# A change to a kernel

A Trainium2 kernel in Tile. Each change is traced through the code before it is run; then its result is given, and at the end why.

## The inputs

From the reference program:

~~~python
D_MODEL = 2048
BATCH = 1
SEQ = 256
DEPTH = 1
N_MIXERS = 2
N_A_LAYERS = (DEPTH + N_MIXERS - 1) // N_MIXERS
N_B_LAYERS = DEPTH // N_MIXERS
HGRN_EXPAND = 128
HGRN_HEADS = D_MODEL // HGRN_EXPAND
HGRN_KEY_DIM = HGRN_HEADS * HGRN_EXPAND
HGRN_HEAD_V = D_MODEL // HGRN_HEADS
CHUNK = 64
CONV_WIDTH = 3
FFN_DIM = 5632
EPS = 1e-6
kernel_name = "bidir_hgrn2_shortconv_convffn_hybrid"
_drawn_inputs = setup_inputs
def setup_inputs(seed: int = 0) -> dict:
    key = jax.random.key(seed)
    ks = jax.random.split(key, 16)
    D, K, F = D_MODEL, HGRN_KEY_DIM, FFN_DIM
    nrm = lambda k, shape, scale: jax.random.normal(k, shape, jnp.float32) * scale
    return {
        "x": nrm(ks[0], (BATCH, SEQ, D), 1.0),
        "hgrn_w_in": nrm(ks[1], (N_A_LAYERS, D, 3 * K + 2 * D), D ** -0.5),
        "hgrn_w_out": nrm(ks[2], (N_A_LAYERS, D, D), D ** -0.5),
        "hgrn_gnorm": 1.0 + nrm(ks[3], (N_A_LAYERS, HGRN_HEAD_V), 0.02),
        "hgrn_lower_bounds": nrm(ks[4], (2, N_A_LAYERS, K), 1.0),
        "sconv_w_in": nrm(ks[5], (N_B_LAYERS, D, 3 * D), D ** -0.5),
        "sconv_w_conv": nrm(ks[6], (N_B_LAYERS, CONV_WIDTH, D), CONV_WIDTH ** -0.5),
        "sconv_w_out": nrm(ks[7], (N_B_LAYERS, D, D), D ** -0.5),
        "ffn_w_in": nrm(ks[8], (DEPTH, D, 2 * F), D ** -0.5),
        "ffn_w_conv": nrm(ks[9], (DEPTH, CONV_WIDTH, 2 * F), CONV_WIDTH ** -0.5),
        "ffn_w_out": nrm(ks[10], (DEPTH, F, D), F ** -0.5),
        "norm_pre_mix": 1.0 + nrm(ks[11], (DEPTH, D), 0.02),
        "norm_post_mix": 1.0 + nrm(ks[12], (DEPTH, D), 0.02),
        "norm_pre_ffn": 1.0 + nrm(ks[13], (DEPTH, D), 0.02),
        "norm_post_ffn": 1.0 + nrm(ks[14], (DEPTH, D), 0.02),
    }
def setup_inputs(seed=0):
    import zlib
    import numpy as np
    out = dict(_drawn_inputs(seed))
    spreads = {}
    factors = {'hgrn_gnorm': 3.392, 'norm_post_mix': 3.532, 'norm_pre_ffn': 3.352, 'norm_post_ffn': 4.829}
    for name, (base, spread) in spreads.items():
        noise = np.random.default_rng([zlib.crc32(name.encode()), seed]).standard_normal(out[name].shape)
        drawn = base * np.exp(spread * noise) if base else spread * noise
        out[name] = __import__('jax').numpy.asarray(drawn.astype(out[name].dtype))
    for name, factor in factors.items():
        out[name] = (out[name] * factor).astype(out[name].dtype)
    return out
~~~

## The kernel

This version passes the check below.

~~~python
from collections import deque
from contextlib import ExitStack
import numpy as np
import concourse.bass as bass
import concourse.tile as tile
from concourse import mybir
from concourse._compat import with_exitstack
from concourse.masks import make_identity
F32 = mybir.dt.float32
F32R = mybir.dt.float32r
U8 = mybir.dt.uint8
AF = mybir.ActivationFunctionType
ALU = mybir.AluOpType
AX = mybir.AxisListType
P = 128
T = 256
D = 2048
KT = D // P
NH = 16
HG = 4
NG = NH // HG
FF = 5632
FT = FF // P
NJ = FF // 512
EPS = 1e-6
NLEV = 7
LOOK = 3
WARM = 18
ORDER = [(s, g) for g in range(NG - 1) for s in "qfbgv"][:-1]
ORDER += [("q", NG - 1), ("f", NG - 1), ("b", NG - 1), ("v", NG - 2), ("g", NG - 1), ("v", NG - 1)]
C_PRE = 0
C_PREF = C_PRE + KT
C_GN = C_PREF + KT
C_LB = C_GN + 1
C_CW = C_LB + 2 * NH
C_END = C_CW + 3 * 2 * FT
@with_exitstack
def encoder_layer(
    ctx: ExitStack,
    tc: tile.TileContext,
    x: bass.AP,
    w_in: bass.AP,
    w_o: bass.AP,
    w_up: bass.AP,
    w_dn: bass.AP,
    par: bass.AP,
    post: bass.AP,
    masks: bass.AP,
    out: bass.AP,
):
    nc = tc.nc
    V, S, G = nc.vector, nc.scalar, nc.gpsimd
    def pool(stack, name, bufs=1, **kw):
        return stack.enter_context(tc.tile_pool(name=name, bufs=bufs, **kw))
    const = pool(ctx, "const")
    small = pool(ctx, "small")
    wraw = pool(ctx, "wraw", 3)
    wspl = pool(ctx, "wspl", 4)
    astack = ExitStack()
    acts = pool(astack, "acts", side="right")
    ps_g = pool(ctx, "ps_g", 4, space=bass.MemoryType.PSUM)
    ps_t = pool(ctx, "ps_t", 2, space=bass.MemoryType.PSUM)
    ps_s = pool(ctx, "ps_s", 2, space=bass.MemoryType.PSUM)
    def stile(n, name):
        return small.tile([P, n], F32, name=name, tag=name)
    prm = const.tile([P, C_END], F32, name="prm")
    ident = const.tile([P, P], F32, name="ident")
    mneg = const.tile([P, 2 * HG], F32, name="mneg")
    mk = const.tile([P, NLEV - 1, P], U8, name="mk")
    x_v = x.rearrange("(m p) d -> p m d", p=P)
    out_v = out.rearrange("(m p) d -> p m d", p=P)
    chunks = []
    chunks += [(w_in, 4 * "qfbvg".index(s) + g, 4) for s, g in ORDER]
    chunks += [(w_o, n, 4) for n in range(4)]
    C_UP = len(chunks)
    chunks += [(w_up, c, 4) for j in range(NJ) for c in (j, NJ + j)]
    chunks += [(w_dn, n, NJ) for n in range(4)]
    subs = [(ci, s) for ci, (_, _, nkg) in enumerate(chunks) for s in range(2 * nkg)]
    raws, parts = {}, {}
    at = {"prep": 0, "use": 0, "chunk": 0, "load": 0}
    soon, later, extra = deque(), deque(), []
    def step():
        if soon or later:
            (soon or later).popleft()()
    def load(pieces=1):
        ci, s = subs[at["load"]]
        wd, c, _ = chunks[ci]
        raw = wraw.tile([P, 4, 512], F32, name="raw", tag="raw")
        src = wd[c, s // 2].rearrange("p (k n) -> p k n", n=512)
        w = 4 // pieces
        raws[ci, s // 2] = raw
        at["load"] += 2
        for i in range(pieces):
            nc.sync.dma_start(raw[:, w * i : w * i + w], src[:, w * i : w * i + w])
            yield
    def prep(upto):
        while at["prep"] < min(upto, len(subs)):
            i = at["prep"]
            if at["load"] <= i:
                list(load())
            ci, s = subs[i]
            src = raws[ci, s // 2][:, 2 * (s % 2) : 2 * (s % 2) + 2, :]
            pl, sfx = (extra[0], str(s)) if ci == C_UP - 1 and s >= 2 * chunks[ci][2] - 4 else (wspl, "")
            hi = pl.tile([P, 2, 512], F32R, name="whi", tag="whi" + sfx)
            lo = pl.tile([P, 2, 512], F32R, name="wlo", tag="wlo" + sfx)
            for j in [slice(0, 1), slice(1, 2)] if i == 0 else [slice(0, 2)]:
                S.copy(hi[:, j], src[:, j])
                V.tensor_tensor(lo[:, j], src[:, j], hi[:, j].bitcast(F32), op=ALU.subtract)
            parts[ci, s] = (hi, lo)
            at["prep"] += 1
    def flush():
        while soon or later:
            step()
    def gemm(xh, xl, order="plain", need=None, pre=None, mid=None):
        ci = at["chunk"]
        at["chunk"] += 1
        nsub = 2 * chunks[ci][2]
        base = subs.index((ci, 0))
        both = lambda r: [(s, m) for s in r for m in range(2)]
        each = lambda r: [(s, m) for m in range(2) for s in r]
        if order == "plain":
            seq = both(range(nsub))
        elif order == "head":
            seq = each(range(4)) + both(range(4, nsub))
        else:
            seq = both(range(nsub - 4)) + each(range(nsub - 4, nsub))
        ps = [ps_g.tile([P, 512], F32, name="pg", tag="pg") for _ in range(2)]
        for s, m in seq:
            if s == need:
                flush()
            if pre and m == 0:
                pre(s)
            if order == "head" and s < 4:
                ahead = 4 + m * s
            elif order == "tail" and s >= nsub - 4 - LOOK:
                late = s - (nsub - 4)
                ahead = nsub + (min(0, 2 * late) if late < 0 else late + 1 if m == 0 else 4)
            else:
                ahead = s + (LOOK if ci else 1)
            prep(base + ahead)
            hi, lo = parts[ci, s]
            for j in range(2):
                k = 2 * s + j
                a, b = xh[:, k, m * P : (m + 1) * P], xl[:, k, m * P : (m + 1) * P]
                mm = nc.tensor.matmul(ps[m], a, hi[:, j, :], start=(k == 0), stop=False)
                if j == 0 and (order == "head" and s < 4 or order == "tail" and m == 1 and s >= nsub - 4):
                    tc.keep_in_program_order(mm)
                nc.tensor.matmul(ps[m], a, lo[:, j, :], start=False, stop=False)
                nc.tensor.matmul(ps[m], b, hi[:, j, :], start=False, stop=(k == 2 * nsub - 1))
            if m == 1 or order == "head" and s < 4:
                step()
            if mid and (s, m) == (nsub - 1, 0):
                mid(ps)
        return ps
    def rsqrt_mean(dst, ss, n):
        V.tensor_scalar(dst, ss, 1.0 / n, EPS, op0=ALU.mult, op1=ALU.add)
        G.tensor_tensor(dst, dst, mneg[:, : dst.shape[1]], op=ALU.pow)
    def two_tiles(dst_fn, srcs, after=None):
        def one(i):
            tp = ps_t.tile([P, 2, T], F32, name="tp", tag="tp")
            for j in range(2):
                for m in range(2):
                    c0 = (2 * i + j) * P
                    nc.tensor.transpose(tp[:, j, m * P : (m + 1) * P], srcs[m][:, c0 : c0 + P], ident)
            dst_fn(i, tp)
            if i == 1 and after:
                after()
        soon.extend([lambda: one(0), lambda: one(1)])
    xh = acts.tile([P, KT, T], F32R, name="xh", tag="ah")
    xl = acts.tile([P, KT, T], F32R, name="xl", tag="al")
    hstack = ExitStack()
    sstack = ExitStack()
    spool = pool(sstack, "start", side="right")
    xs = spool.tile([P, 2, D], F32, name="xs")
    mkf = spool.tile([P, NLEV - 1, P], F32, name="mkf")
    def load_x(a, b):
        nc.sync.dma_start(xs[:, :, a:b], x_v[:, :, a:b])
    nc.sync.dma_start(prm[:, :C_CW], par[:, :C_CW])
    load_x(0, 256)
    first = load(4)
    next(first), next(first)
    load_x(256, 512)
    list(first)
    load_x(512, 1024)
    list(load(2))
    load_x(1024, 1536)
    load_x(1536, 2048)
    make_identity(nc, ident)
    G.memset(mneg, -0.5)
    def load_rest():
        nc.sync.dma_start(prm[:, C_CW:], par[:, C_CW:])
        nc.sync.dma_start(mkf, masks.rearrange("p (l t) -> p l t", t=P))
        V.tensor_copy(mk, mkf)
    warm = ps_t.tile([P, 2, T], F32, name="tp", tag="tp")
    for i in range(WARM):
        nc.tensor.transpose(warm[:, 0, :P], ident, ident)
    lbr = prm[:, C_LB : C_LB + 2 * NH].rearrange("p (n l) -> p n l", l=1)
    lmx, lex, lsm = (spool.tile([P, 2 * NH], F32, name=n) for n in ("lmx", "lex", "lsm"))
    lb, lb1 = stile(2 * NH, "lb"), stile(2 * NH, "lb1")
    V.tensor_reduce(lmx, lbr, axis=AX.X, op=ALU.max)
    V.tensor_tensor(lex, lbr.rearrange("p n l -> p (n l)"), lmx, op=ALU.subtract)
    S.activation(lex, lex, AF.Exp)
    V.tensor_reduce(lsm, lex.rearrange("p (n l) -> p n l", l=1), axis=AX.X, op=ALU.add)
    V.reciprocal(lsm, lsm)
    V.tensor_tensor(lex, lex, lsm, op=ALU.mult)
    V.tensor_tensor(lb, lex, lex, op=ALU.subtract)
    V.tensor_scalar(lb1, lb, -1.0, 1.0, op0=ALU.mult, op1=ALU.add)
    def split_x(k2):
        tp = ps_t.tile([P, 2, T], F32, name="tp", tag="tp")
        for j in range(2):
            k = 2 * k2 + j
            for m in range(2):
                nc.tensor.transpose(tp[:, j, m * P : (m + 1) * P], xs[:, m, k * P : (k + 1) * P], ident)
        for j in range(2):
            k = 2 * k2 + j
            w1 = prm[:, C_PRE + k : C_PRE + k + 1]
            S.activation(xh[:, k, :], tp[:, j, :], AF.Copy, scale=w1)
        for j in range(2):
            k = 2 * k2 + j
            w1 = prm[:, C_PRE + k : C_PRE + k + 1]
            V.scalar_tensor_tensor(
                xl[:, k, :], tp[:, j, :], w1, xh[:, k, :].bitcast(F32), op0=ALU.mult, op1=ALU.subtract
            )
    ss1, rs1 = stile(8, "ss1"), stile(2, "rs1")
    def square_x(q):
        for m in range(2):
            jk = spool.tile([P, 512], F32, name="jk", tag="jk", bufs=2)
            i = 4 * m + q
            c = slice(q * 512, (q + 1) * 512)
            tc.keep_in_program_order(S.activation(jk, xs[:, m, c], AF.Square, accum_out=ss1[:, i : i + 1]))
    def mean_x():
        sx = stile(2, "sx")
        V.tensor_reduce(sx, ss1.rearrange("p (m q) -> p m q", q=4), axis=AX.X, op=ALU.add)
        rsqrt_mean(rs1, sx, D)
    nop = lambda: None
    split_x(0)
    split_x(1)
    ps0 = gemm(xh, xl, pre=lambda s: split_x(s + 2) if 2 * s + 4 < KT else None)
    soon.extend([lambda q=q: square_x(q) for q in range(4)] + [mean_x])
    ps1 = gemm(xh, xl)
    load_rest()
    sstack.close()
    opool = pool(hstack, "oacts", side="right")
    oh = opool.tile([P, KT, T], F32R, name="oh")
    ol = opool.tile([P, KT, T], F32R, name="ol")
    rstack = ExitStack()
    hp = pool(rstack, "hgrn")
    nat = pool(rstack, "nat", 2)
    nsub_h = 2 * HG
    def silu_nat(ps, m, dst):
        sg = nat.tile([P, 512], F32, name="sg", tag="sg")
        S.activation(sg, ps[m], AF.Sigmoid, scale=rs1[:, m : m + 1])
        V.scalar_tensor_tensor(dst, ps[m], rs1[:, m : m + 1], sg, op0=ALU.mult, op1=ALU.mult)
    st = {}
    def do_q(g):
        ps = gemm(xh, xl) if g else ps0
        qn = [nat.tile([P, 512], F32, name="qn", tag="qn") for _ in range(2)]
        for m in range(2):
            silu_nat(ps, m, qn[m])
        qT = hp.tile([P, HG, T], F32, name="qT", tag="qT")
        two_tiles(lambda i, tp: S.copy(qT[:, 2 * i : 2 * i + 2, :], tp), qn)
        st["q", g] = qT
    def do_f(g, d):
        ps = gemm(xh, xl) if g or d else ps1
        sn = [nat.tile([P, 512], F32, name="qn", tag="qn") for _ in range(2)]
        for m in range(2):
            S.activation(sn[m], ps[m], AF.Sigmoid, scale=rs1[:, m : m + 1])
        if d == 0:
            flush()
            st["f", g] = hp.tile([P, 2, HG, T], F32, name="f", tag="f")
            st["k", g] = hp.tile([P, 2, HG, T], F32, name="ks", tag="ks")
            st["d", g] = hp.tile([P, 2, HG, T], F32, name="qs", tag="qs")
        f, kk, qq = st["f", g][:, d], st["k", g][:, d], st["d", g][:, 1 - d]
        def put(i, tp):
            for j in range(2):
                h = 2 * i + j
                c = d * NH + g * HG + h
                V.tensor_scalar(
                    f[:, h, :], tp[:, j, :], lb1[:, c : c + 1], lb[:, c : c + 1], op0=ALU.mult, op1=ALU.add
                )
        def rest():
            V.tensor_scalar(kk, f, -1.0, 1.0, op0=ALU.mult, op1=ALU.add)
            V.tensor_tensor(qq, st["q", g], f, op=ALU.mult)
        two_tiles(put, sn, rest)
    def cut(t, off, dims):
        return bass.AP(t.tensor, t.offset + off, [list(t.ap[0])] + dims)
    def halves(t, m, c0=0, n=HG * T):
        return cut(t, c0, [[2 * m, n // (2 * m)], [HG * T + m, 2], [1, m]])
    def do_scores(g):
        q, ks, qs = st["q", g], st["k", g], st["d", g]
        Sd = hp.tile([P, nsub_h, P], F32, name="Sd", tag="Sd", bufs=2)
        So = [hp.tile([P, HG, P], F32, name="So", tag=f"So{d}", bufs=2) for d in range(2)]
        st["S", g] = (Sd, So)
        bp = [st["f", g]]
        kc = [None]
        def diag(i):
            if i == 0:
                kc[0] = hp.tile([P, HG, T], F32, name="kc", tag="kc")
                V.tensor_tensor(kc[0], ks[:, 0], ks[:, 1], op=ALU.add)
            sc = ps_s.tile([P, HG, P], F32, name="sc", tag="sc")
            for j in range(HG):
                h, b = (HG * i + j) // 2, (HG * i + j) % 2
                sl = slice(b * P, (b + 1) * P)
                nc.tensor.matmul(sc[:, j, :], kc[0][:, h, sl], q[:, h, sl], start=True, stop=True)
            V.tensor_tensor(
                Sd[:, HG * i : HG * i + HG, :], sc, ident[:, None, :].broadcast_to([P, HG, P]), op=ALU.mult
            )
            if i == 1:
                gather(1)
        def gather(m):
            kc[0] = hp.tile([P, HG, T], F32, name="kc", tag="kc")
            S.copy(kc[0].rearrange("p h (n two m) -> p (h n) two m", two=2, m=m), halves(ks, m))
        def level(lev):
            m = 1 << lev
            scs = []
            for i in range(2):
                sc = ps_s.tile([P, HG, P], F32, name="sc", tag="sc")
                for j in range(HG):
                    h, b = (HG * i + j) // 2, (HG * i + j) % 2
                    sl = slice(b * P, (b + 1) * P)
                    r = halves(qs, m, h * T + b * P, P)
                    nc.tensor.matmul(sc[:, j, :], kc[0][:, h, sl], r, start=True, stop=True)
                scs.append(sc)
            w = HG * T // m
            act = lambda t: cut(t, 0, [[HG * T + m, 2], [2 * m, w // 2], [1, m]])
            V.tensor_tensor(act(ks), act(ks), cut(bp[0], 1, [[w - 1, 2], [2, w // 2], [0, m]]), op=ALU.mult)
            if lev < NLEV - 1:
                gather(2 * m)
            V.tensor_tensor(act(qs), act(qs), cut(bp[0], w + 1, [[-(w + 1), 2], [2, w // 2], [0, m]]), op=ALU.mult)
            if lev < NLEV - 1:
                nbp = hp.tile([P, 2, w // 2], F32, name="bp", tag=f"bp{lev}")
                bv = cut(bp[0], 0, [[2, w], [1, 2]])
                V.tensor_tensor(nbp.rearrange("p d n -> p (d n)"), bv[:, :, 0], bv[:, :, 1], op=ALU.mult)
                bp[0] = nbp
            for i, sc in enumerate(scs):
                sd = Sd[:, HG * i : HG * i + HG, :]
                if lev == NLEV - 1:
                    S.copy(sd[:m, :, m:], sc[:m, :, m:])
                    S.copy(sd[m:, :, :m], sc[m:, :, :m])
                else:
                    V.copy_predicated(sd, mk[:, lev, None, :].broadcast_to([P, HG, P]), sc)
        def across(d):
            sc = ps_s.tile([P, HG, P], F32, name="sc", tag="sc")
            s0, t0 = d * P, (1 - d) * P
            for h in range(HG):
                nc.tensor.matmul(
                    sc[:, h, :], ks[:, d, h, s0 : s0 + P], qs[:, 1 - d, h, t0 : t0 + P], start=True, stop=True
                )
            S.copy(So[d], sc)
        later.extend([lambda: diag(0), lambda: diag(1)])
        later.extend([lambda lev=lev: level(lev) for lev in range(NLEV)])
        later.extend([lambda: across(0), lambda: across(1)])
    def do_g(g):
        ps = gemm(xh, xl)
        sg = [nat.tile([P, 512], F32, name="gg", tag=f"gg{m}", bufs=1) for m in range(2)]
        for m in range(2):
            silu_nat(ps, m, sg[m])
        st["g", g] = sg
    def do_v(g):
        ps = gemm(xh, xl)
        v = hp.tile([P, 2, 512], F32, name="v", tag="v")
        for m in range(2):
            S.activation(v[:, m, :], ps[m], AF.Copy, scale=rs1[:, m : m + 1])
        st["v", g] = v
    def do_o(g):
        (Sd, So), v, sg = st["S", g], st["v", g], st["g", g]
        og = []
        def one(b):
            o = ps_s.tile([P, HG, P], F32, name="sc", tag="sc")
            for h in range(HG):
                cs = slice(h * P, (h + 1) * P)
                nc.tensor.matmul(o[:, h, :], Sd[:, 2 * h + b, :], v[:, b, cs], start=True, stop=False)
                nc.tensor.matmul(o[:, h, :], So[1 - b][:, h, :], v[:, 1 - b, cs], start=False, stop=True)
            sso = small.tile([P, HG], F32, name="sso", tag="sso", bufs=2)
            sq = nat.tile([P, 512], F32, name="sg", tag="sg")
            for h in range(HG):
                S.activation(sq[:, h * P : (h + 1) * P], o[:, h, :], AF.Square, accum_out=sso[:, h : h + 1])
            ro = small.tile([P, HG], F32, name="ro", tag="ro", bufs=2)
            rsqrt_mean(ro, sso, P)
            t = nat.tile([P, 512], F32, name="og", tag="og")
            for h in range(HG):
                cs = slice(h * P, (h + 1) * P)
                V.scalar_tensor_tensor(t[:, cs], o[:, h, :], ro[:, h : h + 1], sg[b][:, cs], op0=ALU.mult, op1=ALU.mult)
            og.append(t)
        gn = prm[:, C_GN : C_GN + 1]
        def put(i, tp):
            sl = slice(g * HG + 2 * i, g * HG + 2 * i + 2)
            S.activation(oh[:, sl, :], tp, AF.Copy, scale=gn)
            V.scalar_tensor_tensor(ol[:, sl, :], tp, gn, oh[:, sl, :].bitcast(F32), op0=ALU.mult, op1=ALU.subtract)
        soon.extend([lambda: one(0), lambda: one(1)])
        two_tiles(put, og)
    for part, g in ORDER:
        if part == "q":
            do_q(g)
        elif part == "f":
            do_f(g, 0)
        elif part == "b":
            do_f(g, 1)
            do_scores(g)
        elif part == "g":
            do_g(g)
        else:
            do_v(g)
            do_o(g)
    ps0 = gemm(oh, ol, need=6)
    rstack.close()
    xpool = pool(ctx, "xpool")
    x2 = xpool.tile([P, 2, D], F32, name="x2")
    bstack = ExitStack()
    bpool = pool(bstack, "bpool", side="right")
    wp = bpool.tile([P, D], F32, name="wp")
    mw = bpool.tile([P, 2, D], F32, name="mw")
    nc.sync.dma_start(wp, post[0:1, :].broadcast_to([P, D]))
    nc.sync.dma_start(x2, x_v)
    def project(xh_, xl_, sfx, ps0, wp, mw, jp, done):
        ss = stile(8, "ss" + sfx)
        part = stile(2, "part" + sfx)
        rs = stile(2, "rs" + sfx)
        def take(n, m, ps):
            cs = slice(n * 512, (n + 1) * 512)
            jk = jp.tile([P, 512], F32, name="jk", tag="jk", bufs=2)
            i = 4 * m + n
            S.activation(jk, ps[m], AF.Square, accum_out=ss[:, i : i + 1])
            if n == 3:
                r = rs[:, m : m + 1]
                V.tensor_scalar(r, ss[:, i : i + 1], 1.0 / D, part[:, m : m + 1], op0=ALU.mult, op1=ALU.add)
                G.tensor_tensor(r, r, mneg[:, :1], op=ALU.pow)
            V.tensor_tensor(mw[:, m, cs], ps[m], wp[:, cs], op=ALU.mult)
            if n == 3:
                done(m, r)
        for n in range(4):
            if n < 3:
                ps = ps0 if n == 0 else gemm(xh_, xl_)
                take(n, 0, ps)
            else:
                V.tensor_reduce(part, ss.rearrange("p (m q) -> p m q", q=4)[:, :, :3], axis=AX.X, op=ALU.add)
                V.tensor_scalar(part, part, 1.0 / D, EPS, op0=ALU.mult, op1=ALU.add)
                ps = gemm(xh_, xl_, "tail", mid=lambda ps: take(3, 0, ps))
            take(n, 1, ps)
    h2h = acts.tile([P, KT, T], F32R, name="h2h", tag="ah")
    h2l = acts.tile([P, KT, T], F32R, name="h2l", tag="al")
    ss2, sx2, rs2 = stile(8, "ss2"), stile(2, "sx2"), stile(2, "rs2")
    def mix_done(m, rs):
        ms = slice(m * P, (m + 1) * P)
        def add(n):
            cs = slice(n * 512, (n + 1) * 512)
            V.scalar_tensor_tensor(x2[:, m, cs], mw[:, m, cs], rs, x2[:, m, cs], op0=ALU.mult, op1=ALU.add)
        def split(n):
            if n < 3:
                add(n + 1)
            tp = ps_t.tile([P, 4, P], F32, name="tp", tag="tp")
            for j in range(4):
                nc.tensor.transpose(tp[:, j, :], x2[:, m, n * 512 + j * P : n * 512 + (j + 1) * P], ident)
            for j in range(4):
                k = 4 * n + j
                w1 = prm[:, C_PREF + k : C_PREF + k + 1]
                S.activation(h2h[:, k, ms], tp[:, j, :], AF.Copy, scale=w1)
            for j in range(4):
                k = 4 * n + j
                w1 = prm[:, C_PREF + k : C_PREF + k + 1]
                V.scalar_tensor_tensor(
                    h2l[:, k, ms], tp[:, j, :], w1, h2h[:, k, ms].bitcast(F32), op0=ALU.mult, op1=ALU.subtract
                )
        def square(n):
            jk = bpool.tile([P, 512], F32, name="jk", tag="jk", bufs=2)
            i = 4 * m + n
            c = slice(n * 512, (n + 1) * 512)
            tc.keep_in_program_order(S.activation(jk, x2[:, m, c], AF.Square, accum_out=ss2[:, i : i + 1]))
        sp[m] = [lambda n=n: split(n) for n in range(4)]
        sq[m] = [lambda n=n: square(n) for n in range(4)]
        add(0)
        if m == 0:
            soon.extend([nop] + sp[0][:2] + [nop])
        else:
            soon.extend([nop, sp[1][0], sp[1][1], sp[0][2], sp[1][2], sp[0][3], sp[1][3]])
            soon.extend([lambda n=n: (sq[0][n](), sq[1][n]()) for n in range(4)])
    sp, sq = {}, {}
    extra.append(bpool)
    project(oh, ol, "m", ps0, wp, mw, bpool, mix_done)
    ps0 = gemm(h2h, h2l, "head")
    flush()
    V.tensor_reduce(sx2, ss2.rearrange("p (m q) -> p m q", q=4), axis=AX.X, op=ALU.add)
    rsqrt_mean(rs2, sx2, D)
    bstack.close()
    hstack.close()
    gpool = pool(ctx, "gpool")
    gh = gpool.tile([P, FT, T], F32R, name="gh")
    gl = gpool.tile([P, FT, T], F32R, name="gl")
    cstack = ExitStack()
    cp = pool(cstack, "cp")
    fn = pool(cstack, "fn", 2)
    def up(c, done):
        ps = gemm(h2h, h2l) if c else ps0
        un = [fn.tile([P, 512], F32, name="un", tag="un") for _ in range(2)]
        for m in range(2):
            S.activation(un[m], ps[m], AF.Copy, scale=rs2[:, m : m + 1])
        acc = cp.tile([P, 4, T], F32, name="acc", tag="acc", bufs=2)
        def put(i, tp):
            for j in range(2):
                ct = 4 * c + 2 * i + j
                cw = [prm[:, C_CW + 3 * ct + r : C_CW + 3 * ct + r + 1] for r in range(3)]
                a, z = acc[:, 2 * i + j, :], tp[:, j, :]
                S.activation(a, z, AF.Copy, scale=cw[1])
            for j in range(2):
                ct = 4 * c + 2 * i + j
                cw = [prm[:, C_CW + 3 * ct + r : C_CW + 3 * ct + r + 1] for r in range(3)]
                a, z = acc[:, 2 * i + j, :], tp[:, j, :]
                V.scalar_tensor_tensor(a[:, 1:T], z[:, 0 : T - 1], cw[0], a[:, 1:T], op0=ALU.mult, op1=ALU.add)
                V.scalar_tensor_tensor(a[:, 0 : T - 1], z[:, 1:T], cw[2], a[:, 0 : T - 1], op0=ALU.mult, op1=ALU.add)
        two_tiles(put, un, lambda: done(acc))
    for j in range(NJ):
        gate = []
        def gate_done(a, gate=gate):
            S.activation(a, a, AF.Silu)
            gate.append(a)
        def val_done(a, gate=gate, j=j):
            sl = slice(4 * j, 4 * j + 4)
            V.tensor_tensor(a, gate[0], a, op=ALU.mult)
            S.copy(gh[:, sl, :], a)
            V.tensor_tensor(gl[:, sl, :], a, gh[:, sl, :].bitcast(F32), op=ALU.subtract)
        up(j, gate_done)
        up(NJ + j, val_done)
    ps0 = gemm(gh, gl, need=20)
    cstack.close()
    astack.close()
    dpool = pool(ctx, "dpool")
    wp2 = dpool.tile([P, D], F32, name="wp2")
    fw = dpool.tile([P, 2, D], F32, name="fw")
    nc.sync.dma_start(wp2, post[1:2, :].broadcast_to([P, D]))
    def ffn_done(m, rs):
        for n in range(4):
            cs = slice(n * 512, (n + 1) * 512)
            V.scalar_tensor_tensor(fw[:, m, cs], fw[:, m, cs], rs, x2[:, m, cs], op0=ALU.mult, op1=ALU.add)
            nc.sync.dma_start(out_v[:, m, cs], fw[:, m, cs])
    project(gh, gl, "f", ps0, wp2, fw, dpool, ffn_done)
def _masks():
    s, t = np.arange(P)[:, None], np.arange(P)[None, :]
    m = [1 << lev for lev in range(NLEV - 1)]
    mk = np.stack([(s // (2 * i) == t // (2 * i)) & (s // i != t // i) for i in m], axis=1)
    return mk.astype(np.float32).reshape(P, -1)
def _lay(inputs):
    f = lambda n: np.asarray(inputs[n])
    w_in, w_o = f("hgrn_w_in")[0], f("hgrn_w_out")[0]
    w_up, w_dn = f("ffn_w_in")[0], f("ffn_w_out")[0]
    def tiles(w):
        k, n = w.shape
        w = w.reshape(k // 512, 4, P, n // 512, 512).transpose(3, 0, 2, 1, 4)
        return np.ascontiguousarray(w).reshape(n // 512, k // 512, P, 4 * 512)
    cw = f("ffn_w_conv")[0].reshape(3, 2 * FT, P).transpose(2, 1, 0).reshape(P, -1)
    lbd = f("hgrn_lower_bounds")[:, 0].reshape(2, NH, P).transpose(2, 0, 1).reshape(P, -1)
    par = np.concatenate(
        [
            f("norm_pre_mix")[0].reshape(KT, P).T,
            f("norm_pre_ffn")[0].reshape(KT, P).T,
            f("hgrn_gnorm")[0][:, None],
            lbd,
            cw,
        ],
        axis=1,
    )
    post = np.concatenate([f("norm_post_mix"), f("norm_post_ffn")], axis=0)
    c = np.ascontiguousarray
    return {
        "x": c(f("x")[0]),
        "w_in": tiles(w_in),
        "w_o": tiles(w_o),
        "w_up": tiles(w_up),
        "w_dn": tiles(w_dn),
        "par": c(par),
        "post": c(post),
        "masks": _masks(),
    }
def kernel(**inputs):
    import concourse.bacc as bacc
    from concourse.bass_utils import run_bass_kernel_spmd
    nc = bacc.Bacc("TRN2", target_bir_lowering=False, num_devices=1)
    arrays, args = {}, []
    for name, a in _lay(inputs).items():
        arrays[f"in_{name}"] = a
        args.append(nc.dram_tensor(f"in_{name}", a.shape, mybir.dt.from_np(a.dtype), kind="ExternalInput").ap())
    args.append(nc.dram_tensor("out_0", (T, D), F32, kind="ExternalOutput").ap())
    with tile.TileContext(nc, schedule_with_timeline_sim=True) as tc:
        encoder_layer(tc, *args)
    r = run_bass_kernel_spmd(nc, [arrays], core_ids=[0])
    return r.results[0]["out_0"].reshape(1, T, D)
~~~

## The check

Each version is built for the chip and then run in the instruction-level simulator with its race detector on. The run must end, and the outputs must be finite and agree with the reference within bounds. A version can fail by a data race, a semaphore race, a deadlock, NaN or inf, wrong values, a read of memory that it has not written, or a refusal by the build. The simulator fills memory that was never written with NaN and refuses most reads of bytes that still belong to an earlier tile. Tile gives a tile its slot at its first write; tiles of one tag take their slots in the order in which the code first writes them, while other ready work may be reordered; a deadlock over slots is found when the kernel is built.

## Change 1, to the kernel above

~~~diff
--- before.py
+++ after.py
@@ -25,6 +25,7 @@
 EPS = 1e-6
 NLEV = 7
 LOOK = 3
+PACE = 3
 WARM = 18
 ORDER = [(s, g) for g in range(NG - 1) for s in "qfbgv"][:-1]
 ORDER += [("q", NG - 1), ("f", NG - 1), ("b", NG - 1), ("v", NG - 2), ("g", NG - 1), ("v", NG - 1)]
@@ -77,11 +78,15 @@
     chunks += [(w_dn, n, NJ) for n in range(4)]
     subs = [(ci, s) for ci, (_, _, nkg) in enumerate(chunks) for s in range(2 * nkg)]
     raws, parts = {}, {}
-    at = {"prep": 0, "use": 0, "chunk": 0, "load": 0}
+    at = {"prep": 0, "use": 0, "chunk": 0, "load": 0, "skip": 0}
     soon, later, extra = deque(), deque(), []
     def step():
-        if soon or later:
-            (soon or later).popleft()()
+        if soon:
+            soon.popleft()()
+        elif later:
+            at["skip"] = (at["skip"] + 1) % PACE
+            if not at["skip"]:
+                later.popleft()()
     def load(pieces=1):
         ci, s = subs[at["load"]]
         wd, c, _ = chunks[ci]
@@ -110,7 +115,7 @@
             at["prep"] += 1
     def flush():
         while soon or later:
-            step()
+            (soon or later).popleft()()
     def gemm(xh, xl, order="plain", need=None, pre=None, mid=None):
         ci = at["chunk"]
         at["chunk"] += 1
~~~

### Trace

1. Hunks, in order.
- Hunk 1 adds `PACE = 3`, a Python constant.
- Hunk 2 adds `at["skip"]` and rewrites `step()`: `soon` still pops once per call, while `later` pops only on every third call that finds `soon` empty.
- Hunk 3 makes `flush()` pop directly, without the pacing.
- No tile, tag, bank or shape changes. What changes is the program point at which the closures queued in `later` are emitted: `diag`, `level` and `across`, which touch Sd, So0, So1, kc, bp and sc.

2. `flush()`: does it still end? `(soon or later).popleft()()` removes one closure per trip, `soon` first. It drains both queues, as before. Closed.

3. The supply of steps. Chunks of `w_in` have nkg = 4, so `nsub` = 8. In "plain" order `step()` runs at `m == 1`, which gives 8 calls per gemm. The former `step()` popped one closure on each call while any was queued.

4. Demand per group. `do_scores` queues two `diag`, seven `level` and two `across`: 11 closures. The preceding `do_f(g, 1)` has put two transposes in `soon`. Under the old code, gemms g and v gave 16 calls for 2 + 11 = 13 closures. All were emitted before `do_o(g)` queued its work, and no explicit flush stood there.

5. Group 0 by hand after the change.
- ORDER begins q0, f0, b0, g0, v0, q1, f1. At b0 `later` is empty until `do_scores(0)`, and skip is 0.
- Gemm g0: calls 1 and 2 pop the two transposes. Calls 3 to 8 find only `later`, and skip runs 1, 2, 0, 1, 2, 0. Pops: `diag(0)` at call 5 and `diag(1)` at call 8. `do_g` queues nothing.
- Gemm v0: skip runs 1, 2, 0, 1, 2, 0, 1, 2. Pops: `level(0)` at call 3 and `level(1)` at call 6.
- Left in `later`: `level(2)` to `level(6)`, `across(0)`, `across(1)`, seven closures.

6. Is there a flush before `do_o(0)` reads its operands? `do_v(0)` is followed at once by `do_o(0)`. This takes `(Sd, So)` from `st["S", g]`, which holds tile handles set when `do_scores` ran, so there is no Python error. It runs `soon.extend([lambda: one(0), lambda: one(1)])`. The next flush is in `do_f(1, 0)`, after the gemms of q1 and f1. `do_q(1)` calls `gemm(xh, xl)` with `need=None`, so nothing drains there.

7. Gemm q1, call 1: `soon` is not empty, so `one(0)` is emitted. For b = 0 it issues `nc.tensor.matmul(o[:, h, :], So[1 - b][:, h, :], v[:, 1 - b, cs], start=False, stop=True)`, which reads So[1]. The only writer of So[1] is `S.copy(So[d], sc)` in `across(1)`, still at the end of `later`. Call 2 emits `one(1)`, which reads So[0], whose writer `across(0)` is also still queued. Even four `soon` closures and four further calls in q1 come too late: the reads are already in program order ahead of the writes.

8. Could scheduling place the write first? Dependencies follow the traced access order, so a later copy into So is a write after that read, not its producer. No semaphore makes the read wait for `across`. The reordering of ready work cannot turn the later write into the source of an earlier read.

9. What bytes does So[1] hold then? Tag `So1` has two slots in `hp`, and group 0 is its first use. Tile gives a slot at the first write, and none has been traced. Whatever address is taken for the read, no write under that tile precedes it. The simulator's fill there would be NaN, but the read itself is the earlier fault.

10. Sd in the same closure: `Sd[:, 2 * h + b, :]` was written wholly by the two `diag` calls and partly by levels 0 and 1. It is written memory, but blocks for levels 2 to 6 still hold the zero from the identity product. That alone would give wrong values; it ranks after So.

11. Other rotating tiles: could the delay make a cycle instead? qT has one slot. Its group 0 readers in `diag` and `rest` are emitted before `do_q(1)` queues its copy, so that wait can end. The tiles f, ks and qs are re-created after `flush()` in `do_f(1, 0)`, which emits the remaining levels first. No slot cycle appears from these lines.

12. Last group: v2, g3 and v3 supply 24 calls, with 2 + 4 taken by `soon`. The 18 left pop about six of 11 closures, so `do_o(3)` has the same fault.

13. Weighing. The read of So[1] before any write is fixed by emission order on every schedule. Stale Sd and a NaN spread follow it. A refusal by the builder for a tile without a write is conceivable, but no printed line shows such a check. The forecast is a failure by a read of never-written memory, at `one(0)` of group 0.

Verdict before the run: it reads memory that it has not written, or goes out of bounds (chance of passing: 3 in 100).

### Result

The version read memory that it had not written, or went out of bounds.

~~~text
RuntimeError: Attempt to read data for sbuf tensor So_722 (id: 111) accessed memory that's uninitialized
~~~

## Trying a fix

Step 7 found it: `So_722 (id: 111)` is a `So` tile read by `one` before the paced queue emits its `S.copy`. The repair tried here is to finish group g's scores before `do_o(g)` queues its reads, without draining a different group's paced work as `flush()` would.

~~~diff
--- before.py
+++ after.py
@@ -353,4 +353,6 @@
                 )
             S.copy(So[d], sc)
+            if d == 1:
+                st["done", g] = True
         later.extend([lambda: diag(0), lambda: diag(1)])
         later.extend([lambda lev=lev: level(lev) for lev in range(NLEV)])
@@ -369,4 +371,6 @@
         st["v", g] = v
     def do_o(g):
+        while ("done", g) not in st:
+            (soon or later).popleft()()
         (Sd, So), v, sg = st["S", g], st["v", g], st["g", g]
         og = []
~~~

The drain emits seven, six and five closures for groups 0, 1 and 3. Group 2 is complete by the flush in `do_f(3, 0)`, so `do_o(2)` leaves group 3 paced. Both `diag` closures of group 2 come in gemm g2, before `qT` is replaced. No tile or space total grows. The remaining risk is a slot deadlock in the clustered levels, but their order is unchanged, so a pass is expected. Chance of passing: 93 in 100.

The patched version passed the check.

The run confirms that all scores now precede `one` and that the clustered levels cause no slot deadlock; it was not run on a chip. This is a cure, and `PACE` stays. It gives up part of the pacing: by the code 22 of the 44 closures in `later` leave at the pace, 18 in the new loop and four in the flush of `do_f(3, 0)`. The code shows no other place to mend.

## Why change 1 failed

The deciding rule, from the code: `soon` overtakes `later`, so a group's output work in `soon` is safe only if that group's closures in `later` have already drained. In the original, 16 calls covered 13 closures in groups 0 and 1, and that surplus protected the reads there.

By the code a chip would be harmed too (not run): the emitted program multiplies `v` by scores not yet computed.

The trace in hindsight. Steps 5 to 7 decided it, and their counts hold. Step 4 is false as a per-group claim: "gemms g and v gave 16 calls" and "no explicit flush stood there" fit groups 0 and 1. For group 2, `do_f(3, 0)` flushes before `do_o(2)`; for group 3, v2, g3 and v3 give 24 calls for 2 + 4 + 11 = 17 closures. The forecast does not depend on it. The result settles step 13's doubt for this tile only: the build did not refuse a read traced ahead of the tile's first write. The second fault, `Sd` with levels 2 to 6 missing, is absent from the patched version, where the loop in `do_o` emits every remaining level before `one(0)` is queued.

To carry over. When a change slows one queue of deferred emission, count the calls left before each consumer is emitted, and check whether a consumer in a higher-priority queue can overtake its producers.
